# A change to a kernel

A Trainium2 kernel in Tile for eight cores. Each change is traced through the code before it is run; then its result is given, and at the end why.

## The inputs

From the reference program:

~~~python
D_MODEL = 1024
BATCH = 1
SEQ = 1024
DEPTH = 2
LRU_WIDTH = D_MODEL
LRU_BLOCKS = 8
LRU_BLOCK = LRU_WIDTH // LRU_BLOCKS
CONV_WIDTH = 4
LRU_C = 8.0
HEAD_DIM = 64
N_Q_HEADS = D_MODEL // HEAD_DIM
N_KV_HEADS = 2
GQA_GROUP = N_Q_HEADS // N_KV_HEADS
ATTN_WIDTH = N_Q_HEADS * HEAD_DIM
KV_WIDTH = N_KV_HEADS * HEAD_DIM
WINDOW = 128
REL_BUCKETS = 32
REL_MAX_DIST = 128
CHUNK = 128
GMLP_WIDTH = 2 * D_MODEL
GMLP_GROUPS = 8
GMLP_GROUP_DIM = GMLP_WIDTH // GMLP_GROUPS
EPS = 1e-6
N_EVEN = (DEPTH + 1) // 2
N_ODD = DEPTH // 2
IN_A_SPLITS = (LRU_WIDTH, LRU_WIDTH, ATTN_WIDTH, KV_WIDTH, KV_WIDTH, ATTN_WIDTH)
IN_A_WIDTH = sum(IN_A_SPLITS)
OUT_A_WIDTH = LRU_WIDTH + ATTN_WIDTH
IN_C_WIDTH = 3 * GMLP_WIDTH
kernel_name = "hybrid_rglru_swa_sink_chunked_gmlp"
~~~

The reference program's inputs, by name, type and shape, before any split over the cores:

~~~text
x: bfloat16 [1, 1024, 1024]
norm_a: bfloat16 [1, 1024]
w_in_a: bfloat16 [1, 1024, 4352]
conv_w: bfloat16 [1, 4, 1024]
conv_b: bfloat16 [1, 1024]
gate_a_w: bfloat16 [1, 8, 128, 128]
gate_a_b: bfloat16 [1, 1024]
gate_x_w: bfloat16 [1, 8, 128, 128]
gate_x_b: bfloat16 [1, 1024]
lru_lambda: bfloat16 [1, 1024]
q_norm_g: bfloat16 [1, 64]
k_norm_g: bfloat16 [1, 64]
sinks: bfloat16 [1, 16]
w_out_a: bfloat16 [1, 2048, 1024]
rel_bias: bfloat16 [32, 16]
norm_c: bfloat16 [1, 1024]
w_in_c: bfloat16 [1, 1024, 6144]
ln_v_g: bfloat16 [1, 2048]
ln_v_b: bfloat16 [1, 2048]
spatial_w: bfloat16 [1, 8, 128, 128]
spatial_b: bfloat16 [1, 8, 128]
w_out_c: bfloat16 [1, 2048, 1024]
~~~

## The kernel

This version passes the check below.

~~~python
import math
import numpy as np
import ml_dtypes
from concourse import mybir
import concourse.bass as bass
BF = mybir.dt.bfloat16
F32 = mybir.dt.float32
ALU = mybir.AluOpType
ACT = mybir.ActivationFunctionType
AX = mybir.AxisListType
EPS = 1e-6
GROUPS = [list(range(8))]
EIGHT = ("core_a", "core_b", "hbm")
def input_shard_spec():
    return {
        "conv_w": (None, None, EIGHT),
        "conv_b": (None, EIGHT),
        "gate_a_w": (None, EIGHT, None, None),
        "gate_a_b": (None, EIGHT),
        "gate_x_w": (None, EIGHT, None, None),
        "gate_x_b": (None, EIGHT),
        "lru_lambda": (None, EIGHT),
    }
def _tables():
    ident = np.eye(128, dtype=np.float32)
    anti = ident[::-1]
    causal = np.triu(np.ones((128, 128), np.float32))
    consts = np.concatenate([ident, anti, causal], 1)
    w = np.arange(384)
    dist = 255 - w
    ok = (dist >= 0) & (dist < 128)
    d = np.where(ok, dist, 0)
    df = np.maximum(d, 1).astype(np.float32)
    large = 16 + (np.log(df / np.float32(16)) / np.float32(math.log(8.0)) * 16).astype(np.int32)
    bucket = np.where(d < 16, d, np.minimum(large, 31))
    hot = np.zeros((33, 384), np.float32)
    hot[bucket[ok], w[ok]] = 1.0
    hot[32, ~ok] = 1.0
    first = np.zeros((8, 1), np.float32)
    first[0] = -1e9
    return consts.astype(ml_dtypes.bfloat16), hot.astype(ml_dtypes.bfloat16), first
def kernel(tc, ins, outs):
    nc = tc.nc
    out = outs[0]
    ins = {k: v[:] for k, v in ins.items()}
    consts_np, hot_np, first_np = _tables()
    consts_d = nc.inline_tensor(consts_np, name="tab_consts")
    hot_d = nc.inline_tensor(hot_np, name="tab_hot")
    first_d = nc.inline_tensor(first_np, name="tab_first")
    pid = nc.sync.partition_id()
    V, S, T, P = nc.vector, nc.scalar, nc.tensor, nc.gpsimd
    with tc.sbuf_pool(name="per", bufs=1) as per:
        def st(shape, dt, name):
            return per.tile(shape, dt, name=name)
        stream = []
        DATA = mybir.DependencyInfo(mybir.DependencyClass.Sync, mybir.DependencyReason.DATA)
        def load(dst, src, after=None):
            i = nc.sync.dma_start(out=dst, in_=src)
            if len(stream) >= 4:
                tc.add_manual_dep(i.ins, stream[-4].ins.name, DATA, reason="throttle")
            if after is not None:
                tc.add_manual_dep(i.ins, after.ins.name, DATA, reason="behind the gather")
            stream.append(i)
        E = mybir.EngineType
        man = tc.manual_schedule(engines={E.PE, E.DVE, E.Activation, E.Pool, E.SP})
        man.__enter__()
        x_own = st([128, 1024], BF, "x_own")
        xr = ins["x"][0]
        load(x_own[:], xr[bass.ds(pid * 128, 128), :])
        woa = [per.tile([128, 2, 1024], BF, name=f"woa{i}", tag=f"woa{i}") for i in range(8)]
        late = [2, 10, 3, 11]
        def wslot(name, i):
            return per.tile([128, 8, 512], BF, name=name, tag=f"wic{i}")
        wts = st([128, 8, 128], BF, "wts")
        bst = st([128, 8], F32, "bst")
        ncg = st([128, 8], F32, "ncg")
        ident = st([128, 384], BF, "ident")
        recvL = st([128, 8, 128], BF, "recvL")
        recvA = st([128, 8, 128], BF, "recvA")
        I128 = ident[:, 0:128]
        J128 = ident[:, 128:256]
        causT = ident[:, 256:384]
        S.dma_start(out=ident[:], in_=consts_d[:])
        pool_a_cm = tc.sbuf_pool(name="pa", bufs=1)
        pa = pool_a_cm.__enter__()
        ps_cm = tc.psum_pool(name="psa", bufs=1)
        ps = ps_cm.__enter__()
        def at(shape, dt, name, bufs=1, tag=None):
            return pa.tile(shape, dt, name=name, bufs=bufs, tag=tag or name)
        def bank(dt=F32):
            return ps.tile([128, 512 if dt == F32 else 1024], dt, name="s", tag="s", bufs=4)
        def wide():
            return ps.tile([128, 1024], F32, name="w", tag="w", bufs=2)
        hT = at([128, 8, 8, 128], BF, "hT")
        recvG = at([128, 8, 128], BF, "recvG")
        coll = tc.collective(replica_groups=GROUPS, shared_outs=[hT[:], recvL[:], recvG[:]], sems=6, stream="a")
        cc = coll.__enter__()
        w_in = ins["w_in_a"][0].rearrange("(k p) n -> p k n", p=128)
        wkv = at([128, 8, 256], BF, "wkv")
        for q in range(2):
            load(wkv[:, q * 4:q * 4 + 4, :], w_in[:, q * 4:q * 4 + 4, 3072:3328])
        x_prev = at([128, 1024], BF, "x_prev", 1, "xp")
        load(x_prev[:], xr[bass.ds(((pid + 7) % 8) * 128, 128), :])
        pm = at([128, 1], F32, "pm")
        nc.sync.dma_start(out=pm[:], in_=first_d[bass.ds(pid, 1), :].broadcast_to([128, 1]))
        wq = [wslot("wq0", 8), wslot("wq1", 0)]
        wa = at([128, 3, 8, 128], BF, "wa")
        def load_q(n, parts):
            for q in parts:
                load(wq[n][:, 2 * q:2 * q + 2], w_in[:, 2 * q:2 * q + 2, 2048 + n * 512:2560 + n * 512])
        def load_a(i, off, after=None):
            load(wa[:, i], w_in[:, :, bass.ds(pid * 128 + off, 128)], after)
        load_a(0, 0)
        load_q(0, [0])
        prm = at([128, 24], BF, "prm")
        S.dma_start(out=prm[:, 0:8], in_=ins["norm_a"][0].rearrange("(k p) -> p k", p=128))
        relb = at([33, 16], BF, "relb")
        hot = at([33, 384], BF, "hot")
        V.memset(relb[32:33, :], -1e9)
        S.dma_start(out=relb[0:32, :], in_=ins["rel_bias"])
        S.dma_start(out=hot[:], in_=hot_d[:])
        gqk = at([128, 2, 64], BF, "gqk")
        P.dma_start(out=gqk[:, 0], in_=ins["q_norm_g"].broadcast_to([128, 64]))
        P.dma_start(out=gqk[:, 1], in_=ins["k_norm_g"].broadcast_to([128, 64]))
        for i, nm in enumerate(["conv_b", "gate_a_b", "gate_x_b", "lru_lambda"]):
            P.dma_start(out=prm[:, 20 + i:21 + i], in_=ins[nm].rearrange("o p -> p o"))
        prf = at([128, 8], F32, "prf")
        epst = st([128, 3], F32, "epst")
        V.memset(epst[:, 2:3], -0.5)
        six = st([128, 1], F32, "six")
        V.memset(six[:], 1.0 / 16)
        V.memset(epst[:, 0:1], EPS)
        V.memset(epst[:, 1:2], 64 * EPS)
        V.tensor_scalar(prf[:], prm[:, 0:8], 32.0, None, ALU.mult)
        pf = bank()
        T.matmul(pf[0:16, 0:384], lhsT=relb[:], rhs=hot[:], start=True, stop=True)
        fb = at([16, 384], BF, "fb")
        V.tensor_copy(fb[:], pf[0:16, 0:384])
        fd = nc.dram_tensor("bias_rows", [16, 384], BF)
        def norm_stats(x, both):
            sq = at([128, 1024], BF, "sq", 1, "t2k")
            ssx = at([128, 2], F32, "ssx", 2)
            rsx = at([128, 1], F32, "rsx", 2)
            S.activation(sq[:, 0:512], x[:, 0:512], ACT.Square, accum_out=ssx[:, 0:1])
            if both:
                V.scalar_tensor_tensor(sq[:, 512:1024], x[:, 512:1024], 1.0, x[:, 512:1024], ALU.mult, ALU.mult, accum_out=ssx[:, 1:2])
            else:
                S.activation(sq[:, 512:1024], x[:, 512:1024], ACT.Square, accum_out=ssx[:, 1:2])
            return ssx, rsx
        def norm_pow(ssx, rsx):
            V.scalar_tensor_tensor(rsx[:], ssx[:, 0:1], 1024 * EPS, ssx[:, 1:2], ALU.add, ALU.add)
            P.tensor_tensor(rsx[:], rsx[:], epst[:, 2:3], ALU.pow)
        def norm_diag(rsx):
            rsl = at([128, 1], F32, "rsl", 2)
            dgx = at([128, 2, 128], BF, "dgx", 2)
            rhi = at([128, 1], BF, "rhi", 2)
            V.tensor_copy(rhi[:], rsx[:])
            V.tensor_scalar(dgx[:, 0, :], I128, rsx[:], None, ALU.mult)
            V.tensor_tensor(rsl[:], rsx[:], rhi[:], ALU.subtract)
            V.tensor_scalar(dgx[:, 1, :], I128, rsl[:], None, ALU.mult)
            return dgx
        def norm_mm(x, dgx, pt, q, n):
            for k in range(n):
                kk = q * n + k
                for c in range(2):
                    T.matmul(pt[:, k, :], lhsT=x[:, kk * 128:(kk + 1) * 128], rhs=dgx[:, c, :], start=(k == 0 and c == 0), stop=(k == n - 1 and c == 1))
        def norm_lo(hi, lo, pts):
            for kk in range(8):
                V.scalar_tensor_tensor(lo[:, kk, :], pts[kk], prf[:, kk:kk + 1], hi[:, kk, :], ALU.mult, ALU.subtract)
        hi_o = at([128, 8, 128], BF, "hi_o")
        lo_o = at([128, 8, 128], BF, "lo_o")
        hi_p = at([128, 8, 128], BF, "hi_p", 1, "xap")
        lo_p = at([128, 8, 128], BF, "lo_p", 1, "xbp")
        so = norm_stats(x_own, True)
        norm_pow(*so)
        sp = norm_stats(x_prev, False)
        dgo = norm_diag(so[1])
        pto = [bank()[:, 0:256].rearrange("p (k t) -> p k t", k=2) for _ in range(4)]
        for q in range(4):
            norm_mm(x_own, dgo, pto[q], q, 2)
            ks = slice(2 * q, 2 * q + 2)
            last_hi = V.tensor_tensor(hi_o[:, ks, :], pto[q], prf[:, ks].unsqueeze(2).broadcast_to([128, 2, 128]), ALU.mult)
            sl = hT[:, ks, :, :]
            inc = cc.remote_dma_broadcast_einops(sl, hi_o[:, ks, :], remote_sem=cc.sems[q], repeat="R p k t -> S p k R t")
            cc.wait_inc(cc.sems[q], inc, acquire=[sl])
            if q == 0:
                norm_pow(*sp)
        dgp = norm_diag(sp[1])
        ptp = wide()[:].rearrange("p (q k t) -> p q k t", q=2, k=4)
        for q in range(2):
            norm_mm(x_prev, dgp, ptp[:, q], q, 4)
        norm_lo(hi_o, lo_o, [pto[kk // 2][:, kk % 2] for kk in range(8)])
        for kk in range(8):
            S.activation(hi_p[:, kk, :], ptp[:, kk // 4, kk % 4], ACT.Copy, scale=prf[:, kk:kk + 1])
        norm_lo(hi_p, lo_p, [ptp[:, kk // 4, kk % 4] for kk in range(8)])
        h_own = (hi_o, lo_o)
        h_prev = (hi_p, lo_p)
        load_a(1, 1024, last_hi)
        load_q(0, [1, 2, 3])
        load_q(1, [0, 1, 2, 3])
        load_a(2, 3328)
        P.dma_start(out=fd[:], in_=fb[:])
        gw = at([128, 256], BF, "gw")
        P.dma_start(out=gw[:, 0:128], in_=ins["gate_a_w"][0, 0])
        P.dma_start(out=gw[:, 128:256], in_=ins["gate_x_w"][0, 0])
        P.dma_start(out=prm[:, 16:20], in_=ins["conv_w"][0].rearrange("w p -> p w"))
        snk = at([128, 16], BF, "snk")
        P.dma_start(out=snk[:], in_=ins["sinks"][0:1, :].broadcast_to([128, 16]))
        P.dma_start(out=prm[:, 8:16], in_=ins["norm_c"][0].rearrange("(k p) -> p k", p=128))
        bsb = at([128, 8], BF, "bsb")
        wsn = at([128, 8, 128], BF, "wsn")
        bias = at([128, 16, 256], BF, "bias")
        fap = fd[:]
        for q in range(4):
            load(bias[:, 4 * q:4 * q + 4], bass.AP(fap.tensor, q * 4 * 384, [[1, 128], [384, 4], [1, 256]]))
        def bias_mask(q):
            V.tensor_scalar(bias[:, 4 * q:4 * q + 4, 0:128], bias[:, 4 * q:4 * q + 4, 0:128], pm[:], None, ALU.add)
        w_oa = ins["w_out_a"][0].rearrange("(k p) n -> p k n", p=128)
        w_ic = ins["w_in_c"][0].rearrange("(k p) n -> p k n", p=128)
        w_oc = ins["w_out_c"][0].rearrange("(k p) n -> p k n", p=128)
        for i in range(8):
            for q in range(2):
                load(woa[i][:, q], w_oa[:, 2 * i + q])
        wic = {}
        def load_c(n):
            if n not in late:
                t = wslot(f"wic{n}", n)
                wic[n] = [t[:, 0:4, :], t[:, 4:8, :]]
            for q in range(4):
                load(wic[n][q // 2][:, (q % 2) * 2:(q % 2) * 2 + 2], w_ic[:, 2 * q:2 * q + 2, n * 512:(n + 1) * 512])
        prl = at([128, 16], F32, "prl")
        s2 = at([128, 1], F32, "s2")
        ns2 = at([128, 1], F32, "ns2")
        l1 = at([128, 1], F32, "l1")
        l2 = at([128, 1], F32, "l2")
        hba = at([128, 2], F32, "hba")
        gf = at([128, 64], F32, "gf")
        nsnk = at([128, 16], F32, "nsnk")
        snkf = at([128, 16], F32, "snkf")
        dg = at([128, 4, 128], BF, "dg")
        def derive_1():
            V.tensor_copy(prl[:, 12:16], prm[:, 20:24])
            V.scalar_tensor_tensor(gf[:], gqk[:, 0], 8.0, gqk[:, 1], ALU.mult, ALU.mult)
            lam = prl[:, 15:16]
            V.tensor_scalar(l1[:], lam, -1.0, None, ALU.mult)
            V.tensor_tensor(l2[:], l1[:], lam, ALU.min)
            V.tensor_scalar(hba[:], prl[:, 13:15], 0.5, None, ALU.mult)
            S.activation(l2[:], l2[:], ACT.Exp)
            S.activation(l2[:], l2[:], ACT.Ln, bias=1.0)
        def derive_2():
            V.scalar_tensor_tensor(s2[:], l1[:], 0.0, l2[:], ALU.max, ALU.add)
            V.tensor_scalar(ns2[:], s2[:], -8.0, None, ALU.mult)
            V.tensor_scalar(s2[:], s2[:], -4.0, None, ALU.mult)
            V.tensor_copy(prl[:, 0:12], prm[:, 8:20])
            V.tensor_scalar(nsnk[:], snk[:], -1.0, None, ALU.mult)
            V.tensor_copy(snkf[:], snk[:])
            V.tensor_copy(ncg[:], prl[:, 0:8])
            for k in range(4):
                V.tensor_scalar(dg[:, k, :], I128, prl[:, 8 + k:9 + k], None, ALU.mult)
        kT = at([128, 2, 2, 256], BF, "kT")
        vt = at([128, 2, 2, 72], BF, "vt")
        V.memset(vt[:, :, :, 64:65], 2.0)
        def inv_norm(src, heads):
            w = heads * 64
            sqk = at([128, 512], F32, "sqk", 1, "t2k")
            ss = at([128, 8], F32, "ss", 2)
            S.activation(sqk[:, 0:w], src, ACT.Square)
            V.tensor_reduce(ss[:, 0:heads], sqk[:, 0:w].rearrange("p (a b) -> p a b", a=heads), AX.X, ALU.add)
            V.tensor_scalar(ss[:, 0:heads], ss[:, 0:heads], 64 * EPS, None, ALU.add)
            P.tensor_tensor(ss[:, 0:heads], ss[:, 0:heads], epst[:, 2:3].broadcast_to([128, heads]), ALU.pow)
            return ss[:, 0:heads].unsqueeze(2).broadcast_to([128, heads, 64])
        def keys_mm(h):
            hi, lo = h
            pk = bank()
            for k in range(8):
                T.matmul(pk[:, 0:256], lhsT=hi[:, k, :], rhs=wkv[:, k, :], start=(k == 0), stop=False)
            for k in range(8):
                T.matmul(pk[:, 0:128], lhsT=lo[:, k, :], rhs=wkv[:, k, 0:128], start=False, stop=(k == 7))
            return pk
        def keys_norm(pk, slot):
            rs = inv_norm(pk[:, 0:128], 2)
            S.copy(vt[:, slot, :, 0:64], pk[:, 128:256].rearrange("p (g d) -> p g d", g=2))
            k32 = at([128, 2, 64], F32, "k32", 2)
            kg = at([128, 2, 64], F32, "kg", 2)
            khl = at([128, 2, 2, 2, 64], BF, "khl", 2)
            V.tensor_tensor(kg[:], pk[:, 0:128].rearrange("p (g d) -> p g d", g=2), gf[:].unsqueeze(1).broadcast_to([128, 2, 64]), ALU.mult)
            V.tensor_tensor(k32[:], kg[:], rs, ALU.mult)
            V.tensor_copy(khl[:, :, 0, :, :], k32[:].unsqueeze(2).broadcast_to([128, 2, 2, 64]))
            V.tensor_tensor(khl[:, :, 1, :, :], k32[:].unsqueeze(2).broadcast_to([128, 2, 2, 64]), khl[:, :, 0, :, :], ALU.subtract)
            return khl
        def keys_t(khl, slot):
            pt = bank(BF)
            for g in range(2):
                for c in range(2):
                    T.transpose(pt[:, (g * 2 + c) * 128:(g * 2 + c + 1) * 128], khl[:, g, c].rearrange("p a b -> p (a b)"), I128)
            V.tensor_copy(kT[:, :, :, slot * 128:(slot + 1) * 128], pt[:, 0:512].rearrange("p (g c t) -> p g c t", g=2, c=2))
        qT = [at([128, 8, 128], BF, f"qT{n}") for n in range(2)]
        def queries(n):
            hi, lo = h_own
            pq = bank()
            for c, h in enumerate((hi, lo)):
                for k in range(8):
                    T.matmul(pq[:], lhsT=h[:, k, :], rhs=wq[n][:, k, :], start=(k == 0 and c == 0), stop=(k == 7 and c == 1))
            return pq
        def queries_scale(pq, rs):
            q32 = at([128, 8, 64], F32, "q32", 1)
            V.tensor_tensor(q32[:], pq[:].rearrange("p (h d) -> p h d", h=8), rs, ALU.mult)
            return q32
        def queries_split(q32):
            qhl = at([128, 8, 2, 64], BF, "qhl", 1)
            V.tensor_copy(qhl[:, :, 0, :], q32[:])
            V.tensor_tensor(qhl[:, :, 1, :], q32[:], qhl[:, :, 0, :], ALU.subtract)
            return qhl
        def queries_t(n, qhl):
            pt = bank(BF)
            for h in range(8):
                T.transpose(pt[:, h * 128:(h + 1) * 128], qhl[:, h].rearrange("p a b -> p (a b)"), I128)
            S.copy(qT[n][:, 0:4].rearrange("p h t -> p (h t)"), pt[:, 0:512])
            return pt
        def queries_t2(n, pt):
            V.tensor_copy(qT[n][:, 4:8].rearrange("p h t -> p (h t)"), pt[:, 512:1024])
        def scores(g):
            sc = wide()
            sv = sc[:].rearrange("p (h j) -> p h j", h=4)
            kg = g // 2
            for b in range(2):
                T.matmul(sv[:, 2 * b:2 * b + 2, :], lhsT=J128, rhs=bias[:, 4 * g + 2 * b:4 * g + 2 * b + 2, :], start=True, stop=False)
                for h in range(2):
                    hd = 4 * g + 2 * b + h
                    for c in range(2):
                        T.matmul(sv[:, 2 * b + h, :], lhsT=qT[hd // 8][:, hd % 8, :], rhs=kT[:, kg, c, :], start=False, stop=(h == 1 and c == 1))
            return sv
        def softmax(g, sv):
            mx = at([128, 4], F32, "mx", 2)
            es = at([128, 4], F32, "es", 2)
            pe = at([128, 4, 256], BF, "pe", 2)
            hs = slice(4 * g, 4 * g + 4)
            V.tensor_reduce(mx[:], sv, AX.X, ALU.max)
            V.scalar_tensor_tensor(mx[:], mx[:], -1.0, nsnk[:, hs], ALU.mult, ALU.min)
            P.tensor_tensor(es[:], mx[:], snkf[:, hs], ALU.add)
            for h in range(4):
                S.activation(pe[:, h, :], sv[:, h, :], ACT.Exp, bias=mx[:, h:h + 1])
            S.activation(es[:], es[:], ACT.Exp)
            return pe, es
        def probs_t(g, pe, on_act=False):
            pp = bank(BF)
            for h in range(4):
                for c in range(2):
                    T.transpose(pp[:, (h * 2 + c) * 128:(h * 2 + c + 1) * 128], pe[:, h, c * 128:(c + 1) * 128], I128)
            pT = at([128, 4, 2, 128], BF, "pT", 2)
            (S.copy if on_act else V.tensor_copy)(pT[:].rearrange("p h c q -> p (h c q)"), pp[:])
            return pT
        def values(g, pT, es):
            kg = g // 2
            po = bank()
            for h in range(4):
                for c in range(2):
                    T.matmul(po[:, h * 72:h * 72 + 65], lhsT=pT[:, h, c, :], rhs=vt[:, c, kg, 0:65], start=(c == 0), stop=(c == 1))
            pov = po[:, 0:288].rearrange("p (h d) -> p h d", h=4)
            rd = at([128, 4], F32, "rd", 2)
            V.scalar_tensor_tensor(rd[:], es[:], 2.0, pov[:, :, 64], ALU.mult, ALU.add)
            V.reciprocal(rd[:], rd[:])
            V.tensor_tensor(yb[:, g * 256:(g + 1) * 256].rearrange("p (h d) -> p h d", h=4), pov[:, :, 0:64], rd[:].unsqueeze(2).broadcast_to([128, 4, 64]), ALU.mult)
        zaT = at([128, 3 + 1024], BF, "zaT")
        V.memset(zaT[:, 0:3], 0.0)
        xa = at([128, 1024], BF, "xa")
        sg = at([128, 1024], BF, "sg")
        ti = at([128, 1024], F32, "ti")
        aa = at([128, 1024], F32, "aa")
        a2 = at([128, 1024], F32, "a2")
        hbuf = a2
        def zmat(m, hh):
            p = bank()
            for k in range(8):
                T.matmul(p[:], lhsT=wa[:, m, k, :], rhs=hT[:, k, hh * 4:hh * 4 + 4, :], start=(k == 0), stop=(k == 7))
            return p
        def gate_t(p):
            tg = at([128, 512], F32, "tg", 1)
            S.activation(tg[:], p[:], ACT.Tanh, scale=0.5)
            return tg
        def gate_m(p, tg, hh, dst):
            V.scalar_tensor_tensor(dst[:, hh * 512:(hh + 1) * 512], tg[:], 1.0, p[:], ALU.add, ALU.mult)
        def gate(p, hh, dst):
            gate_m(p, gate_t(p), hh, dst)
        def lru_in(hh):
            sl = slice(hh * 512, (hh + 1) * 512)
            pxa = bank()
            for k in range(4):
                T.matmul(pxa[:], lhsT=dg[:, k, :], rhs=zaT[:, hh * 512 + k:hh * 512 + k + 512], start=(k == 0), stop=(k == 3))
            S.activation(xa[:, sl], pxa[:], ACT.Identity, bias=prl[:, 12:13])
        def lru_gates(hh):
            sl = slice(hh * 512, (hh + 1) * 512)
            pri = wide()
            pr = pri[:, 0:512]
            pi = pri[:, 512:1024]
            T.matmul(pr, lhsT=gw[:, 0:128], rhs=xa[:, sl], start=True, stop=True)
            T.matmul(pi, lhsT=gw[:, 128:256], rhs=xa[:, sl], start=True, stop=True)
            tr = aa[:, sl]
            S.activation(tr, pr, ACT.Tanh, bias=hba[:, 0:1], scale=0.5)
            S.activation(ti[:, sl], pi, ACT.Tanh, bias=hba[:, 1:2], scale=0.5)
            S.activation(a2[:, sl], tr, ACT.Exp, bias=ns2[:], scale=ns2[:])
            S.activation(tr, tr, ACT.Exp, bias=s2[:], scale=s2[:])
            V.scalar_tensor_tensor(ti[:, sl], ti[:, sl], 1.0, xa[:, sl], ALU.add, ALU.mult)
        def a2a(dst, src, i):
            inc = cc.remote_dma_broadcast_einops(dst, src, remote_sem=cc.sems[i], rearrange="R p S f -> S p R f")
            cc.wait_inc(cc.sems[i], inc, acquire=[dst])
        yb = at([128, 1024], BF, "yb", 1, "xp")
        pk1 = keys_mm(h_own)
        derive_1()
        kh1 = keys_norm(pk1, 1)
        P.dma_start(out=wsn[:], in_=ins["spatial_w"][0].rearrange("g t s -> t g s"))
        P.dma_start(out=bsb[:], in_=ins["spatial_b"][0].rearrange("g t -> t g"))
        derive_2()
        pz = [zmat(0, 0), zmat(0, 1)]
        for hh in range(2):
            S.copy(zaT[:, 3 + hh * 512:3 + (hh + 1) * 512], pz[hh][:])
        pk0 = keys_mm(h_prev)
        sgb = at([128, 8, 128], BF, "sgb", 1, "xap")
        yT = at([128, 8, 128], BF, "yT", 1, "xbp")
        yf = yT[:].rearrange("p a b -> p (a b)")
        sgbf = sgb[:].rearrange("p a b -> p (a b)")
        kh0 = keys_norm(pk0, 0)
        pg0 = zmat(1, 0)
        keys_t(kh1, 1)
        lru_in(0)
        lru_in(1)
        gate(pg0, 0, sg)
        pg1 = zmat(1, 1)
        keys_t(kh0, 0)
        lru_gates(0)
        for q in range(4):
            bias_mask(q)
        gate(pg1, 1, sg)
        lru_gates(1)
        pq0 = queries(0)
        rs0 = inv_norm(pq0[:], 8)
        S.activation(a2[:], a2[:], ACT.Sqrt, bias=six[:], scale=-1.0 / 16)
        pq1 = queries(1)
        def lru_mul(hh):
            sl = slice(hh * 512, (hh + 1) * 512)
            P.tensor_tensor(ti[:, sl], a2[:, sl], ti[:, sl], ALU.mult)
        def lru_scan(hh):
            sl = slice(hh * 512, (hh + 1) * 512)
            V.tensor_tensor_scan(hbuf[:, sl], aa[:, sl], ti[:, sl], 0.0 if hh == 0 else hbuf[:, 511:512], ALU.mult, ALU.add)
        def lru_out(hh):
            sl = slice(hh * 512, (hh + 1) * 512)
            P.tensor_tensor(yf[:, sl], hbuf[:, sl], sg[:, sl], ALU.mult)
        q0 = queries_scale(pq0, rs0)
        qh0 = queries_split(q0)
        lru_mul(0)
        rs1 = inv_norm(pq1[:], 8)
        lru_mul(1)
        pb0 = zmat(2, 0)
        tb0 = gate_t(pb0)
        qp0 = queries_t(0, qh0)
        queries_t2(0, qp0)
        lru_scan(0)
        gate_m(pb0, tb0, 0, sgbf)
        pw = bank(BF)
        for g in range(8):
            T.transpose(pw[:, g * 128:(g + 1) * 128], wsn[:, g, :], I128)
        sc = {}
        sm = {}
        pT = {}
        sc[0] = scores(0)
        sm[0] = softmax(0, sc[0])
        V.tensor_tensor(wts[:], pw[:].rearrange("p (g t) -> p g t", g=8), causT.unsqueeze(1).broadcast_to([128, 8, 128]), ALU.mult)
        q1 = queries_scale(pq1, rs1)
        qh1 = queries_split(q1)
        pb1 = zmat(2, 1)
        tb1 = gate_t(pb1)
        sc[1] = scores(1)
        qp1 = queries_t(1, qh1)
        pT[0] = probs_t(0, sm[0][0], True)
        sm[1] = softmax(1, sc[1])
        queries_t2(1, qp1)
        lru_out(0)
        lru_scan(1)
        lru_out(1)
        gate_m(pb1, tb1, 1, sgbf)
        a2a(recvL[:], yT[:], 4)
        a2a(recvG[:], sgb[:], 5)
        coll.__exit__(None, None, None)
        sc[2] = scores(2)
        values(0, pT[0], sm[0][1])
        pT[1] = probs_t(1, sm[1][0], True)
        sm[2] = softmax(2, sc[2])
        sc[3] = scores(3)
        values(1, pT[1], sm[1][1])
        sm[3] = softmax(3, sc[3])
        pacc = wide()
        def out_a(src, ks, ns):
            for k in ks:
                for n in ns:
                    T.matmul(pacc[:, n * 512:(n + 1) * 512], lhsT=src[:, k % 8, :], rhs=woa[k // 2][:, k % 2, n * 512:(n + 1) * 512], start=(k == 0), stop=(k == 15))
        out_a(recvL, range(0, 2), range(2))
        pT[2] = probs_t(2, sm[2][0])
        out_a(recvL, range(2, 4), range(2))
        values(2, pT[2], sm[2][1])
        pT[3] = probs_t(3, sm[3][0])
        out_a(recvL, range(4, 6), range(2))
        def att_t(n):
            py = bank(BF)
            for k in range(4):
                T.transpose(py[:, k * 128:(k + 1) * 128], yb[:, (n * 4 + k) * 128:(n * 4 + k + 1) * 128], I128)
            V.tensor_tensor(recvA[:, n * 4:n * 4 + 4, :], py[:, 0:512].rearrange("p (k t) -> p k t", k=4), recvG[:, n * 4:n * 4 + 4, :], ALU.mult)
        att_t(0)
        values(3, pT[3], sm[3][1])
        out_a(recvL, range(6, 8), range(2))
        out_a(recvA, range(8, 12), [0])
        att_t(1)
        V.tensor_copy(bst[:], bsb[:])
        out_a(recvA, range(8, 10), [1])
        for n in [4, 5, 6, 7, 8, 0, 9, 1]:
            load_c(n)
        for i, n in enumerate(late):
            wic[n] = [per.tile([128, 4, 512], BF, name=f"wic{n}_{h}", tag=f"woa{2 * i + h}")[:] for h in range(2)]
        for n in [10, 2, 11, 3]:
            load_c(n)
        pool_a_cm.__exit__(None, None, None)
        with tc.sbuf_pool(name="pc", bufs=1, reuse_waits="tile") as pc:
            def ct(shape, dt, name, bufs=1):
                return pc.tile(shape, dt, name=name, bufs=bufs)
            woc = [ct([128, 2, 1024], BF, f"woc{i}") for i in range(8)]
            lng = ct([128, 2048], BF, "lng")
            lnb = ct([128, 2048], BF, "lnb")
            P.dma_start(out=lng[:], in_=ins["ln_v_g"].broadcast_to([128, 2048]))
            P.dma_start(out=lnb[:], in_=ins["ln_v_b"].broadcast_to([128, 2048]))
            for i in range(8):
                for q in range(2):
                    load(woc[i][:, q], w_oc[:, 2 * i + q])
            x1 = st([128, 1024], F32, "x1")
            x1b = ct([128, 1024], BF, "x1b")
            sq1 = ct([128, 512], BF, "sq1")
            ss1 = ct([128, 2], F32, "ss1")
            hc = ct([128, 8, 128], BF, "hc")
            ptx = ps.tile([128, 2048], BF, name="w", tag="w", bufs=2)
            def residual(n):
                sl = slice(n * 512, (n + 1) * 512)
                V.tensor_tensor(x1b[:, sl], pacc[:, sl], x_own[:, sl], ALU.add)
                V.tensor_tensor(x1[:, sl], pacc[:, sl], x_own[:, sl], ALU.add)
            def norm_c_t(n):
                for k in range(4):
                    T.transpose(ptx[:, n * 1024 + k * 128:n * 1024 + (k + 1) * 128], x1b[:, (n * 4 + k) * 128:(n * 4 + k + 1) * 128], I128)
                V.tensor_tensor(hc[:, 4 * n:4 * n + 4, :], ptx[:, n * 1024:n * 1024 + 512].rearrange("p (k t) -> p k t", k=4), ncg[:, 4 * n:4 * n + 4].unsqueeze(2).broadcast_to([128, 4, 128]), ALU.mult)
                S.activation(sq1[:], x1[:, n * 512:(n + 1) * 512], ACT.Square, accum_out=ss1[:, n:n + 1])
            def zmm(p, n, ks):
                for k in ks:
                    T.matmul(p, lhsT=hc[:, k, :], rhs=wic[n][k // 4][:, k % 4, :], start=(k == 0), stop=(k == 7))
            out_a(recvA, range(12, 16), [0])
            residual(0)
            out_a(recvA, range(10, 14), [1])
            norm_c_t(0)
            out_a(recvA, range(14, 16), [1])
            residual(1)
            pv = [bank() for _ in range(4)]
            for n in range(4):
                zmm(pv[n][:], 4 + n, range(0, 4))
                if n == 0:
                    norm_c_t(1)
            rv = ct([128, 1], F32, "rv")
            hr = ct([128, 1], F32, "hr")
            hr2 = ct([128, 1], F32, "hr2")
            V.tensor_tensor(rv[:], ss1[:, 0:1], ss1[:, 1:2], ALU.add)
            V.tensor_scalar(rv[:], rv[:], 1.0 / 1024, EPS, ALU.mult, ALU.add)
            P.tensor_tensor(hr[:], rv[:], epst[:, 2:3], ALU.pow)
            V.scalar_tensor_tensor(hr2[:], hr[:], 0.5, hr[:], ALU.mult, ALU.mult)
            V.tensor_scalar(hr[:], hr[:], 0.5, None, ALU.mult)
            bn = ct([128, 4, 6], F32, "bn")
            for n in range(4):
                zmm(pv[n][:], 4 + n, range(4, 8))
                V.bn_stats(bn[:, n, :], pv[n][:])
            mv = ct([128, 2], F32, "mv")
            V.bn_aggr(mv[:], bn[:].rearrange("p a b -> p (a b)"))
            c1 = ct([128, 1], F32, "c1")
            c0 = ct([128, 1], F32, "c0")
            V.scalar_tensor_tensor(c1[:], rv[:], EPS, mv[:, 1:2], ALU.mult, ALU.add)
            P.tensor_tensor(c1[:], c1[:], epst[:, 2:3], ALU.pow)
            V.scalar_tensor_tensor(c0[:], mv[:, 0:1], -1.0, c1[:], ALU.mult, ALU.mult)
            vn = ct([128, 2048], BF, "vn")
            for n in range(4):
                sl = slice(n * 512, (n + 1) * 512)
                S.activation(vn[:, sl], pv[n][:], ACT.Identity, bias=c0[:], scale=c1[:])
            for n in range(4):
                sl = slice(n * 512, (n + 1) * 512)
                V.tensor_tensor(vn[:, sl], vn[:, sl], lng[:, sl], ALU.mult)
                V.tensor_tensor(vn[:, sl], vn[:, sl], lnb[:, sl], ALU.add)
            yc = ct([128, 2048], BF, "yc")
            ycT = ct([128, 16, 128], BF, "ycT")
            acc = []
            def yc_t(j):
                pt = bank(BF)
                for k in range(4):
                    T.transpose(pt[:, k * 128:(k + 1) * 128], yc[:, (j * 4 + k) * 128:(j * 4 + k + 1) * 128], I128)
                S.copy(ycT[:, j * 4:j * 4 + 4, :], pt[:, 0:512].rearrange("p (k t) -> p k t", k=4))
            def out_c(n, j):
                for k in range(j * 4, j * 4 + 4):
                    T.matmul(acc[n][:, 0:512], lhsT=ycT[:, k, :], rhs=woc[k // 2][:, k % 2, n * 512:(n + 1) * 512], start=(k == 0), stop=(k == 15))
            for j in range(4):
                sl = slice(j * 512, (j + 1) * 512)
                new = bank if j else wide
                pg, pu = new()[:, 0:512], new()[:, 0:512]
                zmm(pg, 8 + j, range(8))
                tgc = ct([128, 512], F32, "tgc", 2)
                bc = ct([128, 512], F32, "bc", 2)
                S.activation(tgc[:], pg, ACT.Tanh, scale=hr[:])
                zmm(pu, j, range(8))
                psg = bank()
                for g in range(2):
                    gg = 2 * j + g
                    T.matmul(psg[:, g * 256:(g + 1) * 256], lhsT=wts[:, gg, :], rhs=vn[:, gg * 256:(gg + 1) * 256], start=True, stop=True)
                V.scalar_tensor_tensor(tgc[:], tgc[:], 1.0, pg, ALU.add, ALU.mult)
                for g in range(2):
                    gs = slice(g * 256, (g + 1) * 256)
                    V.scalar_tensor_tensor(bc[:, gs], psg[:, gs], bst[:, 2 * j + g:2 * j + g + 1], tgc[:, gs], ALU.add, ALU.mult)
                V.scalar_tensor_tensor(yc[:, sl], pu, hr2[:], bc[:], ALU.mult, ALU.mult)
                if j > 0:
                    if j == 1:
                        acc.append(wide())
                    yc_t(j - 1)
                    out_c(0, j - 1)
            acc.append(wide())
            for j in range(3):
                out_c(1, j)
            yc_t(3)
            ob = ct([128, 1024], BF, "ob")
            ov = out[0].rearrange("(r p) n -> p r n", p=128)
            for n in range(2):
                a, b = n * 512, (n + 1) * 512
                out_c(n, 3)
                V.tensor_tensor(ob[:, a:b], acc[n][:, 0:512], x1[:, a:b], ALU.add)
                gp = per.tile([128, 8, b - a], BF, name=f"gat{n}", tag=f"wic{4 + n}")[:]
                with tc.collective(replica_groups=GROUPS, shared_outs=[gp], sems=1, stream=f"out{n}") as oc:
                    (r,) = oc.sems
                    inc = oc.remote_dma_broadcast_einops(gp, ob[:, a:b], remote_sem=r, repeat="R p f -> S p R f")
                    oc.wait_inc(r, inc, acquire=[gp])
                nc.sync.dma_start(out=ov[:, :, a:b], in_=gp)
        man.__exit__(None, None, None)
        ps_cm.__exit__(None, None, None)
~~~

## The check

Each version is built for the chip and then run in the instruction-level simulator with its race detector on. The run must end, and the outputs must be finite and agree with the reference within bounds. A version can fail by a data race, a semaphore race, a deadlock, NaN or inf, wrong values, a read of memory that it has not written, or a refusal by the build. The simulator fills memory that was never written with NaN and refuses most reads of bytes that still belong to an earlier tile. Tile gives a tile its slot at its first write; tiles of one tag take their slots in the order in which the code first writes them, while other ready work may be reordered; a deadlock over slots is found when the kernel is built.

## Change 1, to the kernel above

~~~diff
--- before.py
+++ after.py
@@ -3,6 +3,7 @@
 import ml_dtypes
 from concourse import mybir
 import concourse.bass as bass
+from concourse.replica_groups import get_cc_xor_peer_info
 BF = mybir.dt.bfloat16
 F32 = mybir.dt.float32
 ALU = mybir.AluOpType
@@ -587,15 +588,14 @@
                 V.tensor_tensor(vn[:, sl], vn[:, sl], lnb[:, sl], ALU.add)
             yc = ct([128, 2048], BF, "yc")
             ycT = ct([128, 16, 128], BF, "ycT")
-            acc = []
+            gat = [per.tile([128, 8, w], BF, name=f"gat{n}", tag=f"wic{4 + n}")[:] for n, w in enumerate([512, 256, 256])]
+            oc_cm = tc.collective(replica_groups=GROUPS, shared_outs=gat, sems=3, stream="out")
+            oc = oc_cm.__enter__()
             def yc_t(j):
                 pt = bank(BF)
                 for k in range(4):
                     T.transpose(pt[:, k * 128:(k + 1) * 128], yc[:, (j * 4 + k) * 128:(j * 4 + k + 1) * 128], I128)
                 S.copy(ycT[:, j * 4:j * 4 + 4, :], pt[:, 0:512].rearrange("p (k t) -> p k t", k=4))
-            def out_c(n, j):
-                for k in range(j * 4, j * 4 + 4):
-                    T.matmul(acc[n][:, 0:512], lhsT=ycT[:, k, :], rhs=woc[k // 2][:, k % 2, n * 512:(n + 1) * 512], start=(k == 0), stop=(k == 15))
             for j in range(4):
                 sl = slice(j * 512, (j + 1) * 512)
                 new = bank if j else wide
@@ -615,25 +615,40 @@
                     V.scalar_tensor_tensor(bc[:, gs], psg[:, gs], bst[:, 2 * j + g:2 * j + g + 1], tgc[:, gs], ALU.add, ALU.mult)
                 V.scalar_tensor_tensor(yc[:, sl], pu, hr2[:], bc[:], ALU.mult, ALU.mult)
                 if j > 0:
-                    if j == 1:
-                        acc.append(wide())
                     yc_t(j - 1)
-                    out_c(0, j - 1)
-            acc.append(wide())
-            for j in range(3):
-                out_c(1, j)
-            yc_t(3)
             ob = ct([128, 1024], BF, "ob")
             ov = out[0].rearrange("(r p) n -> p r n", p=128)
-            for n in range(2):
-                a, b = n * 512, (n + 1) * 512
-                out_c(n, 3)
-                V.tensor_tensor(ob[:, a:b], acc[n][:, 0:512], x1[:, a:b], ALU.add)
-                gp = per.tile([128, 8, b - a], BF, name=f"gat{n}", tag=f"wic{4 + n}")[:]
-                with tc.collective(replica_groups=GROUPS, shared_outs=[gp], sems=1, stream=f"out{n}") as oc:
-                    (r,) = oc.sems
-                    inc = oc.remote_dma_broadcast_einops(gp, ob[:, a:b], remote_sem=r, repeat="R p f -> S p R f")
-                    oc.wait_inc(r, inc, acquire=[gp])
-                nc.sync.dma_start(out=ov[:, :, a:b], in_=gp)
+            pieces = [(0, 512), (512, 768), (768, 1024)]
+            acc = [wide(), wide(), bank()]
+            def out_c(n, ks):
+                a, b = pieces[n]
+                for k in ks:
+                    T.matmul(acc[n][:, 0:b - a], lhsT=ycT[:, k, :], rhs=woc[k // 2][:, k % 2, a:b], start=(k == 0), stop=(k == 15))
+            out_c(0, range(0, 12))
+            yc_t(3)
+            out_c(1, range(0, 8))
+            for n in range(3):
+                a, b = pieces[n]
+                if n == 0:
+                    out_c(0, range(12, 16))
+                elif n == 1:
+                    out_c(1, range(8, 16))
+                else:
+                    out_c(2, range(0, 16))
+                V.tensor_tensor(ob[:, a:b], acc[n][:, 0:b - a], x1[:, a:b], ALU.add)
+            for arm in tc.SwitchCoreId([E.Pool, E.SP], n=128):
+                rank = arm.logical % 8
+                if rank:
+                    peer = get_cc_xor_peer_info(arm.logical, rank, node_id_4=arm.node_id_4)
+                    for n, (a, b) in enumerate(pieces):
+                        oc.remote_dma(gat[n][:, rank, :], ob[:, a:b], remote_sem=oc.sems[n], pid=peer.peer_pid, routing_id=peer.peer_routing_id, dma_engine_mask=peer.peer_dma_mask)
+                else:
+                    oc.wait_entry_barrier(synchronizes=gat)
+                    total = sum(bin(get_cc_xor_peer_info(arm.logical + r, r, node_id_4=arm.node_id_4).peer_dma_mask).count("1") for r in range(1, 8))
+                    for n, (a, b) in enumerate(pieces):
+                        oc.wait_inc(oc.sems[n], total, acquire=[gat[n]])
+                        nc.sync.dma_start(out=ov[:, 0, a:b], in_=ob[:, a:b])
+                        nc.sync.dma_start(out=ov[:, 1:8, a:b], in_=gat[n][:, 1:8, :])
+            oc_cm.__exit__(None, None, None)
         man.__exit__(None, None, None)
         ps_cm.__exit__(None, None, None)
~~~

### Trace

**Step 1. The hunks in order.**
- Hunk 1 imports `get_cc_xor_peer_info`.
- Hunk 2 drops `acc = []` and the old `out_c`. It creates three `gat` tiles under tags `wic4`, `wic5`, `wic6` (widths 512, 256, 256) and opens one collective with three semaphores before the `j` loop.
- Hunk 3 takes the output matmuls out of the `j` loop. It names three column pieces, takes `acc = [wide(), wide(), bank()]`, redefines `out_c(n, ks)` and fills `ob` by piece.
- Its second half replaces the broadcast with `tc.SwitchCoreId([E.Pool, E.SP], n=128)`. Nonzero ranks send their pieces, rank 0 waits and stores to `out`, and the collective is closed afterwards.

**Step 2. Slots of `gat`.** Could a `gat` tile land on weights that are still needed? The tags `wic4` to `wic6` last held the tiles made by `load_c(4)`, `load_c(5)`, `load_c(6)`, of shape [128, 8, 512] BF, which is 8192 bytes per partition. The new tiles need 8·512·2 = 8192, then 8·256·2 = 4096 twice, so no slot grows. The readers are `zmm(pv[n][:], 4 + n, range(0, 4))` and `zmm(pv[n][:], 4 + n, range(4, 8))`, both written above the new allocation. The loop reads `8 + j` and `j`, that is 8 to 11 and 0 to 3, so none of 4 to 6 is read later. Locally the old tiles have ended their use.

**Step 3. The wide PSUM tag.** `wide()` has two slots of 4 KiB, two banks each, and `bank()` has four slots of one bank: 2·2 + 4 = 8 banks, the whole of PSUM. At `j = 0`, `pg` and `pu` take the two wide slots after `pacc` and `ptx`. Their last readers are the two `V.scalar_tensor_tensor` lines that read `pg` and `pu` in that trip. In the old code `acc[0]` took a slot at `j == 1`. Now `acc[0]` is first written by `out_c(0, range(0, 12))` and `acc[1]` by `out_c(1, range(0, 8))`, both after the loop. Neither earlier reader depends on them, so both slots come free.

**Step 4. The narrow PSUM tag.** Can `acc[2] = bank()` block a slot for ever? It is created before the tile inside `yc_t(3)`, yet a slot goes to a tile at its first write. `yc_t(3)` writes its `pt` first; `out_c(2, range(0, 16))` writes `acc[2]` last. By trip, `j = 0` uses one `psg`, while `j = 1` uses `pg`, `pu`, `psg` and the `pt` of `yc_t(0)`. `j = 3` uses four again, then the `pt` of `yc_t(3)`, then `acc[2]`. The fifth and sixth need slots freed by `V` reads of `pg`, `pu` and `psg` at `j = 3`, which wait on no later matmul. The queue order therefore has no cycle here.

**Step 5. Accumulation groups.** Interleaving groups that each start in one bank, on the same partitions, would destroy partial sums, since the Trainium skill's PSUM page says a first matmul clears the written bits of the whole 2 KiB bank on the quadrants it writes. `out_c(0, ...)` runs 0 to 11, then `yc_t(3)`, then `out_c(1, 0..7)`, then `out_c(0, 12..15)`. The three accumulators sit in three different tiles, thus different banks. Each `k` from 0 to 15 is met once: piece 0 as 12 + 4, piece 1 as 8 + 8, piece 2 as 16. `start` fires at 0 and `stop` at 15 for each.

**Step 6. Operands of the output.** `ycT` blocks 0 to 11 come from `yc_t(0)` to `yc_t(2)` in the loop, and blocks 12 to 15 from `yc_t(3)`, all written before use. `woc[k // 2][:, k % 2, a:b]` covers columns 0–512, 512–768, 768–1024. The PSUM operands are at most 512 fp32 wide. The add reads one PSUM tensor and `x1` from SBUF, and writes `ob` in SBUF, which is legal for VectorE. `ob` is filled over all 1024 columns.

**Step 7. Peer arithmetic.** Does a sender reach the right core? For logical core 13, `rank` is 5, and 13 xor 5 is 8, the rank-0 core of that group. For core 1 the peer is 0, and for 7 it is 0. The destination is `gat[n][:, rank, :]`, and the store places index `r` of `gat` in rows `r * 128` of `out`. The first load uses `pid * 128`, so the rows agree where `logical % 8` equals `pid`. Row block 0 is stored from `ob` itself, and `gat[n][:, 0, :]` is never read. Slice shapes are [128, w] on both sides of each send.

**Step 8. Semaphore count.** Rank 0 sums the set bits of `peer_dma_mask` over `r` = 1 to 7, called with `arm.logical + r`, the same arguments as the sender's. Each semaphore `oc.sems[n]` serves one piece, so pieces cannot fill each other's count. This matters because the skill's DMA page warns that two in-flight transfers on one semaphore can satisfy a wait early. Here seven transfers share one semaphore, but only the full total is awaited. Whether each engine of a mask posts exactly one remote increment is inside `remote_dma`, which is not printed.

**Step 9. Entry ordering.** Could a fast sender write core 0's `gat` while core 0 still reads `wic4`? The collective opens with `shared_outs=gat`, after those reads in the code, and rank 0 calls `oc.wait_entry_barrier(synchronizes=gat)`. Senders make no explicit call. The first collective also sends without an explicit barrier call, through the broadcast form. Whether plain `remote_dma` waits likewise in each arm is not shown; this stays the main uncertainty for a data race.

**Step 10. Order inside the switch.** A sender reads `ob`, written by DVE; Tile tracks that read. On rank 0 the stores follow `wait_inc(..., acquire=[gat[n]])`, which ties the read of `gat` to the count. Pool and SP are the only engines in the arms, and the only instructions shown there are remote sends, waits and SP stores. No compute engine waits on an arm afterwards. All arms of a nonzero rank finish after sending, and rank 0 waits only on those sends, so there is no circular wait.

**Step 11. Who writes `out`.** Before, every core stored the whole of `ov`. Now only rank 0 stores: 1 + 7 row blocks by three pieces, which covers 1024 rows and 1024 columns once. The other seven cores write no output. The check's text does not say which core's copy is compared, and the printed lines do not settle it. If all eight were compared, seven unwritten copies would hold NaN.

**Step 12. Weighing.** The compute reordering closes in full: slots, banks, groups and coverage agree. Three points depend on unseen lines: whether each engine of a mask posts exactly one remote increment, the implicit barrier before a plain send, and which core's output counts. The explicit barrier on the one rank that sends nothing fits a design in which sends carry that wait themselves. The riskiest new access is the remote write of `gat[n][:, rank, :]` on rank 0, closed on the reading side by `oc.wait_inc(oc.sems[n], total, acquire=[gat[n]])`. The forecast is a pass, with NaN in unwritten outputs and a race on `gat` as the leading alternatives.

Verdict before the run: it passes the check (chance of passing: 66 in 100).

### Result

The version passed the check.

## Why change 1 passed

A near version read memory that it had not written, or went out of bounds:

~~~text
concourse.bass_interp.WorkerFailure: Worker process crashed during simulation: 7 (exit code 1)
Worker 7 raised RuntimeError: Attempt to read data for sbuf tensor gat0_1049 (id: 164) accessed memory that's potentially conflicting with
- wic4_850 (line 74, id: 123)
~~~

From that version to this one:

~~~diff
--- before.py
+++ after.py
@@ -637,19 +637,18 @@
                     out_c(2, range(0, 16))
                 V.tensor_tensor(ob[:, a:b], acc[n][:, 0:b - a], x1[:, a:b], ALU.add)
-            for arm in tc.SwitchCoreId([E.Pool], n=128):
+            for arm in tc.SwitchCoreId([E.Pool, E.SP], n=128):
                 rank = arm.logical % 8
-                if not rank:
+                if rank:
+                    peer = get_cc_xor_peer_info(arm.logical, rank, node_id_4=arm.node_id_4)
+                    for n, (a, b) in enumerate(pieces):
+                        oc.remote_dma(gat[n][:, rank, :], ob[:, a:b], remote_sem=oc.sems[n], pid=peer.peer_pid, routing_id=peer.peer_routing_id, dma_engine_mask=peer.peer_dma_mask)
+                else:
                     oc.wait_entry_barrier(synchronizes=gat)
-                for n, (a, b) in enumerate(pieces):
-                    if rank:
-                        peer = get_cc_xor_peer_info(arm.logical, rank, node_id_4=arm.node_id_4)
-                        oc.remote_dma(gat[n][:, rank, :], ob[:, a:b], remote_sem=oc.sems[n], pid=peer.peer_pid, routing_id=peer.peer_routing_id, dma_engine_mask=peer.peer_dma_mask)
-                    else:
-                        total = sum(bin(get_cc_xor_peer_info(arm.logical + r, r, node_id_4=arm.node_id_4).peer_dma_mask).count("1") for r in range(1, 8))
+                    total = sum(bin(get_cc_xor_peer_info(arm.logical + r, r, node_id_4=arm.node_id_4).peer_dma_mask).count("1") for r in range(1, 8))
+                    for n, (a, b) in enumerate(pieces):
                         oc.wait_inc(oc.sems[n], total, acquire=[gat[n]])
+                        nc.sync.dma_start(out=ov[:, 0, a:b], in_=ob[:, a:b])
+                        nc.sync.dma_start(out=ov[:, 1:8, a:b], in_=gat[n][:, 1:8, :])
             oc_cm.__exit__(None, None, None)
-            for n, (a, b) in enumerate(pieces):
-                nc.sync.dma_start(out=ov[:, 0, a:b], in_=ob[:, a:b])
-                nc.sync.dma_start(out=ov[:, 1:8, a:b], in_=gat[n][:, 1:8, :])
         man.__exit__(None, None, None)
         ps_cm.__exit__(None, None, None)
~~~

The riskiest place is the read of `gat` that feeds `out`. Only ranks 1 to 7 push, and only rank 0's copy receives. On the other seven cores no send targets `gat`, so their slots still hold what the `wic4` to `wic6` tags held before.

The `else:` arm keeps this right: `oc.wait_inc(oc.sems[n], total, acquire=[gat[n]])` sits in the same arm as both stores, so only the receiving core reads `gat`, after its own count. Row block 0, which nobody sends, comes from `ob`.

The near version had the stores after `oc_cm.__exit__(None, None, None)`, outside the switch, so every core ran them. Its message fits: worker 7 reads `gat0` and meets `wic4`. A dependent after the join waits for the largest count over the arms, and the join pads the other arms up to it. On worker 7 such a wait is met although no bytes arrived. That the padding is what let the read start is likely; the message shows only the read.

The deciding rule, that most reads of bytes that still belong to an earlier tile are refused, comes from the check and the message. That an arm's count stands only for data sent to that core comes from the code and the settled `wait_inc` behaviour.

The trace in hindsight. Step 11 comes nearest, with "Now only rank 0 stores", and step 10 ties that read to `acquire=[gat[n]]`. Neither asks what the other seven cores' `gat` holds, which is the risk the near version met.

Step 10 is false in "rank 0 waits only on those sends": its arm also calls `oc.wait_entry_barrier(synchronizes=gat)`, and `wait_inc` itself holds no engine; the reads of `gat[n]` wait.

The other counts hold on recount: 8 banks, 16 blocks per piece, 13 xor 5 = 8, 1024 rows.

Steps 8, 9 and 11 rested on unprinted lines. For this check the pass settles the count, the entry ordering and the seven cores that store nothing; the chip was not run.

To carry over. When a broadcast to all cores becomes sends to one core, check that every read of the receive buffer runs only on the core that receives, for example inside the arm that announces its count; an unconditional read after the join runs on cores that got no data.
